# A change to a kernel

A Trainium2 kernel in raw Bass. Each change is traced through the code before it is run; then its result is given, and at the end why.

## The inputs

From the reference program:

~~~python
D_MODEL = 1024
BATCH = 1
SEQ = 256
DEPTH = 2
HEAD_DIM = 64
ROPE_THETA = 10000.0
NORM_EPS = 1e-6
GMLP_GROUPS = 4
GMLP_WIDTH = GMLP_GROUPS * HEAD_DIM
GMLP_CHUNK = 128
DIL_CONFIGS = ((128, 1), (512, 4), (2048, 16))
DIL_HEADS_PER_GROUP = 4
DIL_HEADS = DIL_HEADS_PER_GROUP * len(DIL_CONFIGS)
DIL_WIDTH = DIL_HEADS * HEAD_DIM
DIL_OUT_WIDTH = DIL_HEADS_PER_GROUP * HEAD_DIM
EVEN_IN = 2 * GMLP_WIDTH + 3 * DIL_WIDTH
EVEN_OUT = GMLP_WIDTH + DIL_OUT_WIDTH
MOBA_HEADS = 12
MOBA_WIDTH = MOBA_HEADS * HEAD_DIM
MOBA_BLOCK = 256
MOBA_TOPK = 3
MOBA_Q_CHUNK = 16
CONV_WIDTH = 256
CONV_TAPS = 3
ODD_IN = 3 * MOBA_WIDTH + 3 * CONV_WIDTH
ODD_OUT = MOBA_WIDTH + CONV_WIDTH
D_FF = 2816
N_EXPERTS = 8
TOP_K = 2
D_FF_EXPERT = 3584
N_EVEN = (DEPTH + 1) // 2
N_ODD = DEPTH // 2
kernel_name = "hybrid_gmlp_dilated_moba_shortconv_moe"
_drawn_inputs = setup_inputs
def setup_inputs(seed: int = 0) -> dict:
    key = jax.random.key(seed)
    ks = jax.random.split(key, 22)
    def nrm(k, shape, scale):
        return jax.random.normal(k, shape, jnp.float32) * scale
    def gain(k, shape):
        return 1.0 + 0.02 * jax.random.normal(k, shape, jnp.float32)
    ne, no = N_EVEN, N_ODD
    return {
        'x': nrm(ks[0], (BATCH, SEQ, D_MODEL), 1.0),
        'norm_mix': gain(ks[1], (DEPTH, D_MODEL)),
        'norm_ffn': gain(ks[2], (DEPTH, D_MODEL)),
        'w_in_ab': nrm(ks[3], (ne, D_MODEL, EVEN_IN), D_MODEL ** -0.5),
        'gmlp_v_gain': gain(ks[4], (ne, GMLP_WIDTH)),
        'gmlp_ws': nrm(ks[5], (ne, GMLP_GROUPS, GMLP_CHUNK, GMLP_CHUNK), GMLP_CHUNK ** -0.5),
        'gmlp_bs': 1.0 + 0.1 * jax.random.normal(ks[6], (ne, GMLP_GROUPS, GMLP_CHUNK), jnp.float32),
        'dil_q_gain': gain(ks[7], (ne, HEAD_DIM)),
        'dil_k_gain': gain(ks[8], (ne, HEAD_DIM)),
        'w_out_ab': nrm(ks[9], (ne, EVEN_OUT, D_MODEL), EVEN_OUT ** -0.5),
        'ffn_w_gate': nrm(ks[10], (ne, D_MODEL, D_FF), D_MODEL ** -0.5),
        'ffn_w_up': nrm(ks[11], (ne, D_MODEL, D_FF), D_MODEL ** -0.5),
        'ffn_w_down': nrm(ks[12], (ne, D_FF, D_MODEL), D_FF ** -0.5),
        'w_in_cd': nrm(ks[13], (no, D_MODEL, ODD_IN), D_MODEL ** -0.5),
        'moba_q_gain': gain(ks[14], (no, HEAD_DIM)),
        'moba_k_gain': gain(ks[15], (no, HEAD_DIM)),
        'conv_w': nrm(ks[16], (no, CONV_TAPS, CONV_WIDTH), CONV_TAPS ** -0.5),
        'w_out_cd': nrm(ks[17], (no, ODD_OUT, D_MODEL), ODD_OUT ** -0.5),
        'router_w': nrm(ks[18], (no, D_MODEL, N_EXPERTS), D_MODEL ** -0.5),
        'moe_w_gate': nrm(ks[19], (no, N_EXPERTS, D_MODEL, D_FF_EXPERT), D_MODEL ** -0.5),
        'moe_w_up': nrm(ks[20], (no, N_EXPERTS, D_MODEL, D_FF_EXPERT), D_MODEL ** -0.5),
        'moe_w_down': nrm(ks[21], (no, N_EXPERTS, D_FF_EXPERT, D_MODEL), D_FF_EXPERT ** -0.5),
    }
def setup_inputs(seed=0):
    import zlib
    import numpy as np
    out = dict(_drawn_inputs(seed))
    spreads = {}
    factors = {'gmlp_v_gain': 3.596,
     'dil_q_gain': 3.278,
     'dil_k_gain': 4.932,
     'moba_q_gain': 8.0,
     'moba_k_gain': 8.0}
    for name, (base, spread) in spreads.items():
        noise = np.random.default_rng([zlib.crc32(name.encode()), seed]).standard_normal(out[name].shape)
        drawn = base * np.exp(spread * noise) if base else spread * noise
        out[name] = __import__('jax').numpy.asarray(drawn.astype(out[name].dtype))
    for name, factor in factors.items():
        out[name] = (out[name] * factor).astype(out[name].dtype)
    return out
~~~

## The kernel

This version passes the check below. Parts that the changes do not touch are left out, as marked.

~~~python
from contextlib import ExitStack
import numpy as np
import concourse.bass as bass
from concourse import mybir
F32 = mybir.dt.float32
F32R = mybir.dt.float32r
BF16 = mybir.dt.bfloat16
I32 = mybir.dt.int32
ACT = mybir.ActivationFunctionType
ALU = mybir.AluOpType
AX = mybir.AxisListType
P = 128
SEQ, D = 256, 1024
TT = SEQ // P
KD = D // P
# ... lines 16 to 18 left out
GG = 4
# ... lines 20 to 28 left out
RING = 7
TILE = 4096
UNIT = 1024
SPLITS = 4
AHEAD = 2
SLAB = 512
# ... lines 35 to 40 left out
C_ID, C_IOTA, C_UP, C_ONE = 0, 128, 256, 384
# ... lines 42 to 44 left out
C_COLS = C_SPARE + 1
EMPTY = 1024
M_DIL0, M_DIL1, M_CAUSAL = 0, 384, 1152
M_COLS = M_CAUSAL + 256
R_MIX, R_FFN, R_BS, R_CONV = 0, 16, 32, 36
# ... lines 50 to 71 left out
    for t, base in ((0, M_DIL0), (1, M_DIL1)):
# ... lines 73 to 80 left out
def weight_stream(w_in_ab, w_out_ab, ffn_g, ffn_u, ffn_d, w_in_cd, w_out_cd):
    tiles, units = [], []
# ... lines 83 to 85 left out
    def by_rows(t):
        _, nrow, ncol = tiles[t]
        n = UNIT // ncol
        return [(t, r, n, 0, ncol) for r in range(0, nrow, n)]
    def by_columns(t):
        _, nrow, ncol = tiles[t]
# ... lines 92 to 121 left out
def decoder_trunk(nc, x, norm_mix, norm_ffn, w_in_ab, gmlp_v_gain, gmlp_ws, gmlp_bs, dil_q_gain, dil_k_gain,
                  w_out_ab, ffn_w_gate, ffn_w_up, ffn_w_down, w_in_cd, moba_q_gain, moba_k_gain, conv_w,
                  w_out_cd, router_w, moe_w_gate, moe_w_up, moe_w_down, const_f32, const_mask, out):
    tiles, units, first, widths = weight_stream(w_in_ab[0], w_out_ab[0], ffn_w_gate[0], ffn_w_up[0],
# ... lines 126 to 131 left out
    with ExitStack() as ctx:
        base = (nc.sbuf_base + 31) // 32 * 32
# ... lines 134 to 141 left out
        raw = keep("raw_ring", [RING, TILE])
        wh = keep("w_hi", [SPLITS, UNIT], F32R)
        wl = keep("w_lo", [SPLITS, UNIT], F32R)
        xres = keep("x_residual", [TT, D])
        cst = keep("const", [C_COLS])
        colpar = keep("col_params", [48])
# ... lines 148 to 153 left out
        msk = keep("masks", [M_COLS], BF16)
# ... lines 155 to 163 left out
        in_hi, in_lo = (act_hi, ffn_hi, act_hi), (act_lo, ffn_lo, act_lo)
# ... lines 165 to 167 left out
        par_rows = at("par_rows", [P], F32, R1 + 8192)
        row_src = at("row_src", [512], F32, R1 + 8192 + 512)
        ws_in = at("gmlp_ws_in", [GG, P], F32, R1 + 8192 + 512 + 2048)
# ... lines 171 to 184 left out
        c_qT = at("c_qT", [6, SEQ], F32, base + C_SLOT * TILE * 4)
        c_kT = at("c_kT", [6, SEQ], F32, base + C_SLOT * TILE * 4 + 6144)
        c_probs = [at("c_probs0", [512], F32, R1), at("c_probs1", [512], F32, R1 + 2048),
                   at("c_probs2", [512], F32, base + C_SLOT * TILE * 4 + 12288),
                   at("c_probs3", [512], F32, base + C_SLOT * TILE * 4 + 14336)]
# ... lines 190 to 200 left out
        dump = at("square_dump", [D], F32, R1 + 20480)
# ... lines 202 to 208 left out
        y = at("moe_y", [D], F32, R1 + 4096)
        y_hi = at("moe_y_hi", [D], F32R, R1 + 4096)
        y_lo = at("moe_y_lo", [D], F32R, R1 + 16384)
        xg_rows = at("xg_rows", [D], F32, R1 + 8192)
# ... lines 213 to 217 left out
        x_rows = nc.dram_tensor("x_rows", (SEQ, D), F32, kind="Internal").ap()
        sums = nc.dram_tensor("row_sums", (SEQ + P, D), F32, kind="Internal").ap()
        ps = ctx.enter_context(nc.psum_tensor("psum", [P, 8, 512], F32))
        ident = cst[:, C_ID:C_ID + P]
        def sem(name):
# ... lines 223 to 230 stand in the diff
        dve_chain, act_chain, pool_chain = sem("dve_chain"), sem("act_chain"), sem("pool_chain")
        setup_pe, ws_masked, wsT_ready = sem("setup_pe"), sem("ws_masked"), sem("wsT_ready")
        col_ready, row_ready, rope_ready = sem("col_ready"), sem("row_ready"), sem("rope_ready")
# ... lines 234 to 242 left out
        xt_done, xt_hi, xt_lo = sem("xt_done"), sem("xt_hi"), sem("xt_lo")
# ... lines 244 to 249 left out
        masks_loaded, x_rows_stored, x_rows_gathered = sem("masks_loaded"), sem("x_rows_stored"), sem("x_rows_gathered")
# ... lines 251 to 281 left out
        SS, MS, SD, RS = 0, 2, 4, 6
# ... lines 283 to 286 left out
            return small[:, c:c + HEADS]
        T_SEL, T_RANK, T_GATE, T_LG, T_MX, T_DIFF, T_EXP, T_G1, T_G2, T_DEN = 0, 16, 32, 48, 64, 80, 82, 84, 86, 88
        T_TMP, T_POS, T_OVER, T_OIDX, T_W, T_Q, T_JP, T_JG = 96, 112, 136, 144, 152, 176, 192, 216
        T_F, T_CMP, T_CMP2 = 240, 256, 384
        T_GTOK, T_GSLOT, T_SROW = 512, 516, 517
        def bank(b, cols=512):
            return ps[:, b, 0:cols]
        def raw_unit(u):
            t, r0, n, c0, w = units[u]
            _, nrow, ncol = tiles[t]
            full = raw[:, t % RING, 0:nrow * ncol].rearrange("p (k f) -> p k f", f=ncol)
            return full[:, r0:r0 + n, c0:c0 + w]
        def part(buf, u, w):
            return buf[:, u % SPLITS, :].rearrange("p (k f) -> p k f", f=w)
        def split_hi(act, u):
            if u >= U_MOE:
                return
            t, _, _, _, w = units[u]
            if u < 3:
                act.wait_ge(quarter_loaded[u], 16)
            else:
# ... lines 308 to 318 stand in the diff
        def moe_raw(i, q):
            return raw[:, i % RING, q * UNIT:(q + 1) * UNIT]
        def moe_split_hi(act, j, v):
            i, q = divmod(v, TILE // UNIT)
# ... lines 323 to 326 left out
            act.activation(wh[:, v % SPLITS, :], moe_raw(i, q), ACT.Copy).then_inc(hi_ready, 1)
        def moe_split_lo(dve, j, v):
            i, q = divmod(v, TILE // UNIT)
            dve.wait_ge(hi_ready, j * JOB_UNITS + (U_MOE + v + 1))
            dve.tensor_tensor(wl[:, v % SPLITS, :], moe_raw(i, q), wh[:, v % SPLITS, :].bitcast(F32),
                              ALU.subtract).then_inc(lo_ready, 1)
# ... lines 333 to 390 left out
        gain_rows = (R_MIX, R_FFN, R_MIX + KD, R_FFN + KD)
        k_banks = ((7, 6), (3, 2))
        xT_banks = ((2, 6), (6, 4), (2, 4))
# ... lines 394 to 396 left out
        block_slab = [s for s, w in enumerate(widths) for _ in range(w // P)]
        block_first = [sum(w // P for w in widths[:s]) for s in range(len(widths))]
        downs = [(s, c) for s, w in enumerate(widths) for c in range(w // P)]
# ... lines 400 to 408 stand in the diff
                    kind, s = job_steps[i]
                    if static_first and i == RING:
                        store_rows()
                    if static_first and i < RING:
                        sp.wait_ge(lo_ready, tile_last[T_MOE - RING + i] + 1)
                    else:
                        sp.wait_ge(lo_ready, j * JOB_UNITS + (U_MOE + (i - RING + 1) * (TILE // UNIT)))
                    if kind == "d":
                        src = moe_w_down[0, e, s * SLAB:(s + 1) * SLAB, :]
                        dst = raw[:, i % RING, :].rearrange("p (k f) -> p k f", k=4)
                    else:
                        w = moe_w_gate if kind == "g" else moe_w_up
                        src = w[0, e, :, s * SLAB:(s + 1) * SLAB]
                        dst = raw[:, i % RING, :].rearrange("p (k f) -> p k f", k=KD)
                    if len(src.shape) == 3:
                        src = src.rearrange("o (k p) f -> p (o k) f", p=P)
                    else:
                        src = src.rearrange("(k p) f -> p k f", p=P)
                    sp.dma_start(dst, src).then_inc(slot_loaded[i % RING], 16)
            def store_rows():
                sp.wait_ge(xs_rows_ready, 2)
                sp.dma_start(x_rows.rearrange("(t p) d -> p t d", p=P), xs[:, :, :]).then_inc(x_rows_stored, 16)
                sp.wait_ge(res_added, 12)
                sp.dma_start(sums[0:SEQ, :].rearrange("(t p) d -> p t d", p=P), xres[:, :, :]).then_inc(sums_begun, 16)
                sp.dma_start(sums[SEQ:SEQ + P, :], xres[:, 0, :]).then_inc(sums_begun, 16)
            for t, (src, nrow, ncol) in enumerate(tiles):
                if t >= RING:
                    sp.wait_ge(lo_ready, tile_last[t - RING] + 1)
                if t == T_MOE - 1:
                    job_loads(0, 0, True, 0, EARLY)
                    sp.wait_ge(s_done, C_O0 + C_N)
# ... lines 440 to 446 stand in the diff
                else:
                    sp.dma_start(dst, src).then_inc(slot_loaded[t % RING], 16)
                if t == 1:
                    for src, at_, n in ((dil_q_gain, B_DQ, HD), (dil_k_gain, B_DK, HD), (moba_q_gain, B_MQ, HD),
                                        (moba_k_gain, B_MK, HD), (gmlp_v_gain, B_GV, GW)):
                        sp.dma_start(row_src[0:1, at_:at_ + n], src).then_inc(rows_loaded, 16)
                    sp.dma_start(cst[:, P:C_COLS], const_f32[:, P:C_COLS]).then_inc(const_loaded, 16)
                    sp.dma_start(ws_in[:, :, :], gmlp_ws[0].rearrange("g i j -> i g j")).then_inc(ws_loaded, 16)
                    sp.dma_start(par_rows[R_FFN:R_FFN + 16, :], norm_ffn.rearrange("l (k p) -> (l k) p", p=P)).then_inc(par_loaded, 16)
                    sp.dma_start(par_rows[R_BS:R_BS + 4, :], gmlp_bs[0]).then_inc(par_loaded, 16)
                    sp.dma_start(par_rows[R_CONV:R_CONV + 6, :], conv_w[0].rearrange("t (k p) -> (t k) p", p=P)).then_inc(par_loaded, 16)
                if t == RING - 1:
                    sp.dma_start(router[:, :, :], router_w[0].rearrange("(k p) e -> p k e", p=P)).then_inc(router_loaded, 16)
            job_loads(0, 0, True, EARLY)
            with sp.Fori(1, NE - 1) as j:
                job_loads(bass.ds(j, 1), j, False)
            sp.wait_ge(meta_ready, 1)
            jobs = sp.value_load(meta[0:1, 0:1], min_val=NE, max_val=JOBS_MAX)
            with sp.Fori(NE - 1, jobs) as j:
                e = sp.value_load(meta[0:1, bass.ds(j - (NE - 2), 1)], min_val=0, max_val=NE - 1)
                job_loads(bass.ds(e, 1), j, False)
            sp.wait_ge(lo_ready, jobs * JOB_UNITS + (U_MOE - JOB_UNITS + (2 * RING + 1) * (TILE // UNIT)))
            sp.dma_start(raw[0:1, 0, 0:P], const_f32[0:1, 0:P]).then_inc(slot_loaded[0], 16)
            sp.wait_ge(sums_free, jobs)
            sp.dma_start(xres[:, :, :], sums[0:SEQ, :].rearrange("(t p) d -> p t d", p=P)).then_inc(sums_loaded, 16)
            for n in range(2 * TT):
                half, t = divmod(n, TT)
                cs = slice(half * 512, half * 512 + 512)
                sp.wait_ge(last_added, n + 1)
                sp.dma_start(out[0, t * P:(t + 1) * P, cs], xres[:, t, cs]).then_inc(out_stored, 16)
# ... lines 477 to 491 stand in the diff
                    for half in range(2):
                        lo = half * HH
                        hi = HH - lo
                        last = pool.tensor_tensor(
                            rope_t[:, 2 * n + 1, :, lo:lo + HH],
                            cst[:, C_SIN:C_SIN + TT * HD].rearrange("p (t d) -> p t d", t=TT)[:, :, lo:lo + HH],
                            gain[:, hi:hi + HH].unsqueeze(1).broadcast_to([P, TT, HH]), ALU.mult)
                    last = pool.tensor_tensor(
                        rope_t[:, 2 * n, :, :],
                        cst[:, C_COS:C_COS + TT * HD].rearrange("p (t d) -> p t d", t=TT),
# ... lines 502 to 507 left out
            v = uv[:, :, GW:2 * GW].rearrange("p t (g d) -> p t g d", g=GG)
            for t in range(TT):
                rs = small[:, HRS + t * GG:HRS + (t + 1) * GG]
                step(pool.tensor_tensor(v[:, t], v[:, t], rs.unsqueeze(2).broadcast_to([P, GG, HD]), ALU.mult))
# ... lines 512 to 548 left out
            pool.tensor_copy(count_t[:, :, :],
                             cst[:, C_UP:C_UP + 2 * P].rearrange("p (n f) -> p n f", n=2)).then_inc(count_ready, 1)
# ... lines 551 to 587 left out
        def _(pe):
            def three(out_, sh, sl, mh_, ml_, start, stop):
                pe.matmul(out_, sh, mh_, start=start, stop=False)
# ... lines 591 to 597 stand in the diff
                pe.wait_ge(par_loaded, 48)
                pe.transpose(ps[:, 6, 0:R_ROWS], par_rows[0:R_ROWS, :], cst[0:R_ROWS, 0:R_ROWS]).then_inc(setup_pe, 1)
            def setup_rows():
                pe.wait_ge(rows_loaded, 80)
                pe.wait_ge(const_loaded, 16)
                pe.matmul(bank(4), cst[0:1, C_ONE:C_ONE + P], row_src[0:1, :], start=True, stop=True).then_inc(setup_pe, 1)
            def setup_ws():
                pe.wait_ge(ws_masked, 1)
                for g in range(GG):
# ... lines 607 to 613 stand in the diff
                for kk in range(4):
                    k = 4 * half + kk
                    mm = pe.transpose(ps[:, xT_banks[n][t] + half, kk * P:(kk + 1) * P],
                                      xres[:, t, k * P:(k + 1) * P], ident)
                mm.then_inc(xt_done, 1)
            def first_tile(n, u0, later_rows):
                for tt in range(TT):
                    sl = slice(tt * P, tt * P + P)
                    for i in range(4):
# ... lines 623 to 632 stand in the diff
                            mm.then_inc(unit_used, 1)
                        if tt == 0 and i == later_rows:
                            x_T(n, 1, 0)
                            x_T(n, 1, 1)
            def spread_scale(n):
                pe.wait_ge(diag_ready, n)
                pe.matmul(ps[:, 6, 0:SEQ], cst[:, C_ONE:C_ONE + P], row_scale[:, 1, :], start=True, stop=True).then_inc(
                    row_scale_done, 1)
            def project(u0, u1, layer, c0=0):
                u, c = u0, c0
                while u < u1:
                    t = units[u][0]
                    ncol = tiles[t][2]
# ... lines 646 to 654 left out
                    while u < u1 and units[u][0] == t:
                        _, r0, n, _, w = units[u]
                        pe.wait_ge(lo_ready, u + 1)
                        for r in range(n):
                            k = r0 + r
                            for tt in range(TT):
                                sl = slice(tt * P, tt * P + P)
                                mm = three(ps[:, b + tt, 0:ncol], act_hi[:, k, sl], act_lo[:, k, sl],
                                           part(wh, u, w)[:, r, :], part(wl, u, w)[:, r, :], k == 0, k == KD - 1)
# ... lines 664 to 833 left out
            def conv_half(n):
# ... lines 835 to 837 left out
                if half == 0:
                    pe.wait_ge(lo_ready, u + 1)
# ... lines 840 to 880 left out
            def ab_unit(n, tts):
                u = first["out_ab"] + n
                pe.wait_ge(lo_ready, u + 1)
# ... lines 884 to 895 left out
            def out_first(tt):
                u = first["out_cd"]
                if tt == 0:
                    pe.wait_ge(lo_ready, u + 1)
# ... lines 900 to 913 left out
            def out_units(n0, n1):
                for n in range(n0, n1):
                    u = first["out_cd"] + n
                    pe.wait_ge(lo_ready, u + 1)
# ... lines 918 to 926 left out
            def out_last():
                for tt in range(TT):
                    for n in range(4, 8):
                        u = first["out_cd"] + n
                        k = n
                        if tt == 0:
                            pe.wait_ge(lo_ready, u + 1)
# ... lines 934 to 964 left out
            def quiet(times):
                for _ in range(times):
                    pe.matmul(bank(1, P), dump[:, 0:P], dump[:, 0:P], start=True, stop=True)
# ... lines 968 to 997 left out
            def ffn():
                first_tile(1, U_FFN, 1)
                for i in range(4):
                    u = U_FFN + 4 + i
                    _, r0, cnt, _, w = units[u]
                    pe.wait_ge(lo_ready, u + 1)
                    for tt in range(TT):
                        sl = slice(tt * P, tt * P + P)
                        for r in range(cnt):
                            k = r0 + r
                            mm = three(bank(2 + tt), ffn_hi[:, k, sl], ffn_lo[:, k, sl],
                                       part(wh, u, w)[:, r, :], part(wl, u, w)[:, r, :], k == 0, k == KD - 1)
# ... lines 1010 to 1012 left out
                for s in range(1, len(widths)):
                    for bb in range(widths[s] // P):
                        b = block_first[s] + bb
                        j = b - 4
                        for which in range(2):
# ... lines 1018 to 1021 left out
                            pe.wait_ge(lo_ready, u + 1)
                            for k in range(KD):
                                mm = three(ps[:, 2 * which + b % 2, 0:SEQ], part(wh, u, P)[:, k, :], part(wl, u, P)[:, k, :],
# ... lines 1025 to 1029 left out
                    for b in range(block_first[s - 1], min(block_first[s], nblk - 4)):
# ... lines 1031 to 1034 left out
                        pe.wait_ge(lo_ready, u + 1)
                        down(b, u, (0, 1)).then_inc(unit_used, 1)
                        u += 1
                for i in range(4):
                    pe.wait_ge(fh_lo_ready, nblk - 4 + i - 3)
                    pe.wait_ge(lo_ready, u + i + 1)
                    mm = down(nblk - 4 + i, u + i, (0,))
                mm.then_inc(sum_done, 1)
                for i in range(4):
                    down(nblk - 4 + i, u + i, (1,)).then_inc(unit_used, 1)
# ... lines 1045 to 1055 stand in the diff
            project(U_V4L, first["out_ab"], 0, 5)
            heads_T(3, 6)
            attention()
            ffn()
# ... lines 1060 to 1073 left out
            pe.matmul(bank(2), ident, cst[:, 0:512], start=True, stop=True)
# ... lines 1075 to 1081 left out
            def gather(j1):
                pe.wait_ge(x_rows_gathered, 16 * j1)
                for k in range(KD):
                    mm = pe.transpose(ps[:, 1 if k < 4 else 3, (k % 4) * P:(k % 4 + 1) * P],
                                      xg_rows[:, k * P:(k + 1) * P], ident)
# ... lines 1087 to 1103 left out
            def job(j, m):
                for v, (kind, i) in enumerate(job_steps):
# ... lines 1106 to 1114 left out
                    for q in range(4):
                        w = 4 * v + q
                        pe.wait_ge(lo_ready, j * JOB_UNITS + (U_MOE + w + 1))
# ... lines 1118 to 1128 left out
                        else:
                            b = (0 if kind == "g" else 2) + i % 2
                            for r in range(2):
                                k = 2 * q + r
                                cs = slice(r * 512, r * 512 + 512)
                                mm = three(bank(b), xg_hi[:, k, :], xg_lo[:, k, :], wh[:, w % SPLITS, cs],
                                           wl[:, w % SPLITS, cs], k == 0, k == KD - 1)
# ... lines 1136 to 1166 left out
        def _(act):
            def x_hi(n, t, half):
                act.wait_ge(xt_done, 4 * n + 2 * t + half + 1)
                for kk in range(4):
                    k = 4 * half + kk
# ... lines 1172 to 1180 stand in the diff
                if t == 1:
                    act.wait_ge(sq_act, 2 * n + 1)
                act.activation(dump[:, :], xres[:, t, :], ACT.Square, accum_out=small[:, SS + t:SS + t + 1]).then_inc(sq_act, 1)
            def row_root(n):
                act.wait_ge(ms_ready, n + 1)
                act.activation(small[:, SD:SD + 2], small[:, MS:MS + 2], ACT.Sqrt).then_inc(std_ready, 1)
            def copy_scale(n):
# ... lines 1188 to 1199 stand in the diff
                x_hi(0, 1, 1)
                row_square(0, 0)
                row_square(0, 1)
# ... lines 1203 to 1239 left out
            def evict(u_end, c, m, ncol, layer):
                b = (c % 2) * 2
                act.wait_ge(unit_used, u_end)
                dst = pqk[:, :, m * 512:m * 512 + ncol] if m < 3 else pv[:, :, (m - 3) * 512:(m - 3) * 512 + ncol]
# ... lines 1244 to 1246 left out
            def square(dst, which, r):
                at_ = which * QW + r * 6 * HD
                act.activation(dst[:, :, :], pqk[:, :, at_:at_ + 6 * HD], ACT.Square).then_inc(sq_ready, 1)
# ... lines 1250 to 1254 left out
            def project_ab():
# ... lines 1256 to 1266 left out
                act.activation(ws_t[:, :, :], ps[:, 5, :].rearrange("p (g f) -> p g f", g=GG), ACT.Copy).then_inc(wsT_ready, 1)
# ... lines 1268 to 1286 left out
                act.activation(uv[:, 1, :], bank(3), ACT.Gelu_apprx_tanh, scale=small[:, RS + 1:RS + 2]).then_inc(proj_act, 1)
# ... lines 1288 to 1296 left out
            def heads_T():
                act.wait_ge(unit_used, first["out_ab"])
                for i in (0, 3, 4):
                    which, b0 = heads_order[i]
                    act.wait_ge(qkT_done, i + 1)
                    act.activation((qT, kT)[which][:, 2 * b0:2 * b0 + 2, :],
                                   ps[:, heads_banks[i], :].rearrange("p (b f) -> p b f", b=2), ACT.Copy).then_inc(qkT_act, 1)
                evict(first["out_ab"], 5, 4, 256, 0)
                split_hi(act, first["out_ab"] + 3)
            def project_cd(u0, u1):
                u, c = u0, 0
                while u < u1:
                    t = units[u][0]
                    ncol = tiles[t][2]
# ... lines 1311 to 1334 left out
            def attention():
# ... lines 1336 to 1341 left out
                def turned(n):
# ... lines 1343 to 1348 left out
                    act.activation(probs_t[:, n % 2, 0:w],
                                   ps[:, b0:b0 + 1 + tt, :].rearrange("p b f -> p (b f)")[:, 0:w],
                                   ACT.Copy).then_inc(pT_ready, 1)
                def out_hi(t):
                    act.wait_ge(o_done, 2 * t + 2)
                    act.wait_ge(s_done, 8)
                    act.activation(act_hi[:, 2:4, t * P:(t + 1) * P], ps[:, 7 - t, 0:2 * P].rearrange("p (b f) -> p b f", b=2),
                                   ACT.Copy).then_inc(ct_hi, 1)
# ... lines 1357 to 1373 left out
            def c_heads_q():
                act.wait_ge(lo_ready, tile_last[T_MOE - 1 - RING] + 1)
                for i in range(3):
                    act.wait_ge(qkT_done, 6 + i + 1)
                    act.activation(c_qT[:, 2 * i:2 * i + 2, :], ps[:, 4 + i, :].rearrange("p (b f) -> p b f", b=2),
                                   ACT.Copy).then_inc(qkT_act, 1)
            def c_heads_k(t):
                act.wait_ge(qkT_done, 9 + 2 * t + 1)
                act.activation(c_kT[:, 0:4, t * P:(t + 1) * P], ps[:, k_banks[t][0], :].rearrange("p (b f) -> p b f", b=4),
                               ACT.Copy).then_inc(qkT_act, 1)
                act.wait_ge(qkT_done, 9 + 2 * t + 2)
                act.activation(c_kT[:, 4:6, t * P:(t + 1) * P], ps[:, k_banks[t][1], 0:2 * P].rearrange("p (b f) -> p b f", b=2),
                               ACT.Copy).then_inc(qkT_act, 1)
# ... lines 1387 to 1396 left out
            def c_turned(n):
# ... lines 1398 to 1402 left out
                act.activation(c_probs_t[:, n % 2, 0:w], ps[:, 6 + n % 2, 0:w], ACT.Copy).then_inc(pT_ready, 1)
# ... lines 1404 to 1426 left out
            def c_cat_T(r):
# ... lines 1428 to 1430 left out
                act.activation(act_hi[:, 2 * r:2 * r + 2, :], c_oT[:, 2 * r:2 * r + 2, :], ACT.Copy).then_inc(ct_hi, 1)
            def cat_T():
                act.wait_ge(ct_done, 1)
                act.wait_ge(s_done, 8)
                act.activation(act_hi[:, 0:2, :], ps[:, 6, :].rearrange("p (b f) -> p b f", b=2), ACT.Copy).then_inc(ct_hi, 1)
            def ffn():
                act.wait_ge(rstd_ready, 2)
                act.wait_ge(unit_used, U_FFN + 4)
                for t in range(TT):
                    act.activation(fh0[:, t, :], bank(t), ACT.Silu, scale=small[:, RS + t:RS + t + 1]).then_inc(silu0_ready, 1)
# ... lines 1441 to 1444 left out
                for s in range(1, len(widths) + 1):
                    if s < len(widths):
                        for bb in range(widths[s] // P):
# ... lines 1448 to 1455 left out
                            act.activation(fh_hi[:, s % 2, bb, :], fh[:, j % 2, :], ACT.Copy).then_inc(fh_hi_ready, 1)
                            if j == 0:
                                for t in range(TT):
                                    act.wait_ge(h0_done, t + 1)
                                    act.activation(fh_hi[:, 0, :, t * P:(t + 1) * P],
                                                   ps[:, 4 + t, :].rearrange("p (c f) -> p c f", c=4), ACT.Copy).then_inc(h0_hi, 1)
# ... lines 1462 to 1479 left out
            act.activation(act_hi[:, 6:8, :], conv_y[:, :, :], ACT.Copy).then_inc(ct_hi, 1)
# ... lines 1481 to 1489 left out
            def scaled(t):
                act.wait_ge(last_rstd, t + 1)
                act.wait_ge(square_done, t + 1)
                act.activation(xs[:, t, :], xres[:, t, :], ACT.Copy, scale=small[:, RS + t:RS + t + 1]).then_inc(xs_rows_ready, 1)
# ... lines 1494 to 1500 left out
            for half in range(2):
                act.wait_ge(xt_done, 15 + half)
                act.activation(raw_t[:, 4 * half:4 * half + 4, P:2 * P], ps[:, 6 + half, :].rearrange("p (k f) -> p k f", k=4),
                               ACT.Copy).then_inc(raw_ready_act, 1)
# ... lines 1505 to 1508 left out
            def first_gathered():
                for k in range(KD):
# ... lines 1511 to 1513 left out
                    ins = act.activation(xg_hi[:, k, :], ps[:, PAIR_BANKS[k // 2], (k % 2) * P:(k % 2 + 1) * P], ACT.Copy,
                                         scale=colpar[:, g:g + 1])
                    if k % 2 == 1:
                        ins.then_inc((first_pair_hi, xg_hi_ready)[k // 2 % 2], 1)
            def gathered(j1):
                for k in range(KD):
# ... lines 1520 to 1522 left out
                    ins = act.activation(xg_hi[:, k, :], ps[:, 1 if k < 4 else 3, (k % 4) * P:(k % 4 + 1) * P], ACT.Copy,
                                         scale=colpar[:, g:g + 1])
                    if k % 4 == 3:
                        ins.then_inc(xg_hi_ready, 1)
            def turned_h(j, i):
                act.wait_ge(hT_done, SLABS * j + (i + 1))
                act.activation(mh_hi[:, i % 2, :, :], ps[:, 4, :].rearrange("p (c f) -> p c f", c=4), ACT.Copy).then_inc(hT_hi, 1)
            def y_out(m):
                act.wait_ge(unit_used, m * JOB_UNITS + (U_MOE + JOB_UNITS))
                act.wait_ge(sums_free, m + 1)
                act.activation(y[:, 0:512], bank(6), ACT.Copy, scale=rt[:, T_GSLOT:T_GSLOT + 1]).then_inc(y_act, 1)
            act.wait_ge(diff_ready, 1)
            for t in range(TT):
                ins = act.activation(rt[:, T_EXP + t:T_EXP + t + 1], rt[:, T_DIFF + t:T_DIFF + t + 1], ACT.Exp,
                                     scale=small[:, RS + t:RS + t + 1])
# ... lines 1538 to 1541 left out
            def job(j, m):
# ... lines 1543 to 1545 left out
                for v, (kind, i) in enumerate(job_steps):
# ... lines 1547 to 1550 left out
                    if kind == "g":
# ... lines 1552 to 1557 left out
                        if i == 2:
                            act.wait_ge(slot_row_done, j + 1)
                            act.activation(rt[:, T_GSLOT:T_GSLOT + 1], ps[:, 5, 0:1], ACT.Copy).then_inc(gate_row_ready, 1)
# ... lines 1561 to 1569 left out
            for half in range(2):
                if half == 1:
                    act.wait_ge(unit_used, later * JOB_UNITS + (U_MOE + JOB_UNITS))
                act.activation(y_hi[:, half * 512:(half + 1) * 512], bank(6 + half), ACT.Copy,
                               scale=rt[:, T_GSLOT:T_GSLOT + 1]).then_inc(last_hi, 1)
        @block.vector
        def _(dve):
            chain = [0]
            def link(ins):
                chain[0] += 1
# ... lines 1580 to 1588 stand in the diff
                        scalar=colpar[:, g:g + 1], in1=in_hi[n][:, k, t * P:(t + 1) * P].bitcast(F32),
                        op0=ALU.mult, op1=ALU.subtract)
                    if kk % 2 == 1:
                        ins.then_inc(xt_lo, 1)
            def row_mean(n):
                dve.wait_ge(sq_act, 2 * n + 2)
                dve.tensor_scalar(small[:, MS:MS + 2], small[:, SS:SS + 2], 1.0 / D, EPS, ALU.mult,
# ... lines 1596 to 1599 left out
            def diagonal(n):
                dve.wait_ge(rstd_ready, n + 1)
                for t in range(TT):
                    ins = dve.tensor_scalar(row_scale[:, 1, t * P:(t + 1) * P], ident, small[:, RS + t:RS + t + 1], None, ALU.mult)
                ins.then_inc(diag_ready, 1)
            def begin_x():
                dve.wait_ge(setup_pe, 1)
                dve.tensor_copy(colpar[:, 0:16], ps[:, 5, 0:16]).then_inc(col_ready, 1)
# ... lines 1608 to 1615 stand in the diff
                x_lo(0, 1, 1)
                row_mean(0)
                row_inverse(0)
# ... lines 1619 to 1671 left out
            def project_ab():
# ... lines 1673 to 1675 left out
                dve.tensor_copy(colpar[:, 16:R_ROWS], ps[:, 6, 16:R_ROWS]).then_inc(col_ready, 1)
# ... lines 1677 to 1748 left out
            def attention():
# ... lines 1750 to 1771 left out
                def scale(n):
# ... lines 1773 to 1776 left out
                def out_lo(t):
                    dve.wait_ge(ct_hi, 2 + t)
                    dve.tensor_tensor(act_lo[:, 2:4, t * P:(t + 1) * P], ps[:, 7 - t, 0:2 * P].rearrange("p (b f) -> p b f", b=2),
                                      act_hi[:, 2:4, t * P:(t + 1) * P].bitcast(F32), ALU.subtract).then_inc(ct_lo, 1)
                dve.wait_ge(masks_loaded, 16)
# ... lines 1782 to 1844 left out
            def c_cat_T(r):
                dve.wait_ge(ct_hi, 4 + r)
                dve.tensor_tensor(act_lo[:, 2 * r:2 * r + 2, :], c_oT[:, 2 * r:2 * r + 2, :],
                                  act_hi[:, 2 * r:2 * r + 2, :].bitcast(F32), ALU.subtract).then_inc(ct_lo, 1)
            def conv_scaled(z, dst, scale):
                dve.wait_ge(unit_used, first["conv"] + 2 * z + 2)
                dve.tensor_tensor(dst[:, :, :], ps[:, CONV_BANK[z], :].rearrange("p (c f) -> p c f", c=2),
                                  scale.unsqueeze(1).broadcast_to([P, 2, SEQ]), ALU.mult).then_inc(cv_copied, 1)
            def c_attention():
# ... lines 1854 to 1889 left out
                dve.tensor_tensor(act_lo[:, 6:8, :], conv_y[:, :, :], act_hi[:, 6:8, :].bitcast(F32),
                                  ALU.subtract).then_inc(ct_lo, 1)
# ... lines 1892 to 2201 left out
~~~

## The check

Each version is built for the chip and then run in the instruction-level simulator with its race detector on. The run must end, and the outputs must be finite and agree with the reference within bounds. A version can fail by a data race, a semaphore race, a deadlock, NaN or inf, wrong values, a read of memory that it has not written, or a refusal by the build. The simulator fills memory that was never written with NaN and refuses most reads of bytes that still belong to an earlier tile. The race detector takes semaphore waits and drains, with what follows from them, as order. Queue order serves between TensorE's matmuls and transposes, except in the row-tile case below; on another engine it does not order a compute instruction's write after an earlier compute instruction's read, whatever the distance. It also counts as data races, when nothing orders them, two engines on one PSUM bank and 32-partition quadrant, reads included; two matmuls from different row tiles of one tiling mode into one bank and quadrant; and two Pool instructions in which different Q7 cores both read or both write the same 16 partitions, the cores being counted from each operand's start partition. A wait on an engine's compute instruction covers its earlier compute instructions. Most reads of SBUF or PSUM bytes last written under another tensor's name are refused, padding included.

## Change 1, to the kernel above

~~~diff
--- before.py
+++ after.py
@@ -223,8 +223,9 @@
             return ctx.enter_context(nc.semaphore(name))
         slot_loaded = [sem(f"slot_loaded{i}") for i in range(RING)]
         quarter_loaded = [sem(f"quarter_loaded{q}") for q in range(3)]
-        x_loaded = [sem(f"x_loaded{t}") for t in range(TT)]
-        ident_loaded, mix_loaded = sem("ident_loaded"), sem("mix_gains_loaded")
+        x_loaded, x0_half_loaded = [sem(f"x_loaded{t}") for t in range(TT)], sem("x_first_half_loaded")
+        ident_ready, mix_loaded = sem("ident_ready"), sem("mix_gains_loaded")
+        first_hi, first_lo = sem("first_half_hi"), sem("first_half_lo")
         const_loaded, par_loaded = sem("const_loaded"), sem("par_loaded")
         rows_loaded, ws_loaded, router_loaded = sem("rows_loaded"), sem("ws_loaded"), sem("router_loaded")
         hi_ready, lo_ready, unit_used = sem("hi_ready"), sem("lo_ready"), sem("unit_used")
@@ -308,11 +309,23 @@
                 act.wait_ge(slot_loaded[t % RING], 16 * (t // RING + 1))
             if u >= SPLITS:
                 act.wait_ge(unit_used, u - SPLITS + 1)
+            if u == 0:
+                act.activation(part(wh, 0, w)[:, 0, :], raw_unit(0)[:, 0, :], ACT.Copy).then_inc(first_hi, 1)
+                act.activation(part(wh, 0, w)[:, 1, :], raw_unit(0)[:, 1, :], ACT.Copy).then_inc(hi_ready, 1)
+                return
             act.activation(part(wh, u, w), raw_unit(u), ACT.Copy).then_inc(hi_ready, 1)
         def split_lo(dve, u):
             if u >= U_MOE:
                 return
             w = units[u][4]
+            if u == 0:
+                dve.wait_ge(first_hi, 1)
+                dve.tensor_tensor(part(wl, 0, w)[:, 0, :], raw_unit(0)[:, 0, :], part(wh, 0, w)[:, 0, :].bitcast(F32),
+                                  ALU.subtract).then_inc(first_lo, 1)
+                dve.wait_ge(hi_ready, 1)
+                dve.tensor_tensor(part(wl, 0, w)[:, 1, :], raw_unit(0)[:, 1, :], part(wh, 0, w)[:, 1, :].bitcast(F32),
+                                  ALU.subtract).then_inc(lo_ready, 1)
+                return
             dve.wait_ge(hi_ready, u + 1)
             dve.tensor_tensor(part(wl, u, w), raw_unit(u), part(wh, u, w).bitcast(F32),
                               ALU.subtract).then_inc(lo_ready, 1)
@@ -400,9 +413,8 @@
         block = ctx.enter_context(nc.Block())
         @block.sync
         def _(sp):
-            sp.dma_start(xres[:, 0, :], x[0, 0:P, :]).then_inc(x_loaded[0], 16)
-            sp.dma_start(par_rows[R_MIX:R_MIX + 16, :], norm_mix.rearrange("l (k p) -> (l k) p", p=P)).then_inc(mix_loaded, 16)
-            sp.dma_start(cst[:, C_ID:C_ID + P], const_f32[:, C_ID:C_ID + P]).then_inc(ident_loaded, 16)
+            sp.dma_start(xres[:, 0, 0:D // 2], x[0, 0:P, 0:D // 2]).then_inc(x0_half_loaded, 16)
+            sp.dma_start(xres[:, 0, D // 2:D], x[0, 0:P, D // 2:D]).then_inc(x_loaded[0], 16)
             EARLY = 5
             def job_loads(e, j, static_first, begin=0, stop=JOB_TILES):
                 for i in range(begin, stop):
@@ -440,7 +452,7 @@
                     sp.wait_ge(pT_done, C_O0 + 8)
                 dst = raw[:, t % RING, 0:nrow * ncol].rearrange("p (k f) -> p k f", f=ncol)
                 if t == 0:
-                    for q in range(4):
+                    for q in range(2, 4):
                         sp.dma_start(dst[:, 2 * q:2 * q + 2, :], src[:, 2 * q:2 * q + 2, :]).then_inc(
                             quarter_loaded[q] if q < 3 else slot_loaded[0], 16)
                     sp.dma_start(xres[:, 1, :], x[0, P:2 * P, :]).then_inc(x_loaded[1], 16)
@@ -477,15 +489,18 @@
             sp.wait_ge(out_stored, 16 * 2 * TT)
         @block.gpsimd
         def _(pool):
-            pool.wait_ge(ws_loaded, 16)
-            pool.affine_select(out=ws_in[:, :, :], in_=ws_in[:, :, :], compare_op=ALU.is_ge, fill=0.0, base=0,
-                               pattern=[[0, GG], [-1, P]], channel_multiplier=1).then_inc(ws_masked, 1)
-            pool.dma_start(msk[:, :], const_mask).then_inc(masks_loaded, 16)
             n = [0]
             def step(ins):
                 n[0] += 1
                 ins.then_inc(pool_chain, 1)
                 pool.wait_ge(pool_chain, n[0])
+            step(pool.memset(ident, 0.0))
+            pool.affine_select(out=ident, in_=ident, compare_op=ALU.not_equal, fill=1.0, base=0, pattern=[[-1, P]],
+                               channel_multiplier=1).then_inc(ident_ready, 1)
+            pool.wait_ge(ws_loaded, 16)
+            pool.affine_select(out=ws_in[:, :, :], in_=ws_in[:, :, :], compare_op=ALU.is_ge, fill=0.0, base=0,
+                               pattern=[[0, GG], [-1, P]], channel_multiplier=1).then_inc(ws_masked, 1)
+            pool.dma_start(msk[:, :], const_mask).then_inc(masks_loaded, 16)
             def rope_tables(gq, gk):
                 for n, g in enumerate((gq, gk)):
                     gain = rowpar[:, g:g + HD]
@@ -591,7 +606,6 @@
                 pe.matmul(out_, sh, ml_, start=False, stop=False)
                 return pe.matmul(out_, sl, mh_, start=False, stop=stop)
             def setup_mix():
-                pe.wait_ge(ident_loaded, 16)
                 pe.wait_ge(mix_loaded, 16)
                 pe.transpose(ps[:, 5, 0:16], par_rows[0:16, :], cst[0:16, 0:16]).then_inc(setup_pe, 1)
             def setup_columns():
@@ -607,7 +621,10 @@
                     mm = pe.transpose(ps[:, 5, g * P:(g + 1) * P], ws_in[:, g, :], ident)
                 mm.then_inc(setup_pe, 1)
             def x_T(n, t, half):
-                if n == 0:
+                if n == 0 and t == 0 and half == 0:
+                    pe.wait_ge(ident_ready, 1)
+                    pe.wait_ge(x0_half_loaded, 16)
+                elif n == 0:
                     pe.wait_ge(x_loaded[t], 16)
                 else:
                     pe.wait_ge(res_added, 4 * (n - 1) + 2 * t + half + 1)
@@ -623,10 +640,15 @@
                         u = u0 + i
                         _, r0, cnt, _, w = units[u]
                         if tt == 0:
-                            pe.wait_ge(lo_ready, u + 1)
+                            if u == 0:
+                                pe.wait_ge(first_lo, 1)
+                            else:
+                                pe.wait_ge(lo_ready, u + 1)
                         pe.wait_ge(xt_lo, 8 * n + 4 * tt + i + 1)
                         for r in range(cnt):
                             k = r0 + r
+                            if tt == 0 and u == 0 and r == 1:
+                                pe.wait_ge(lo_ready, 1)
                             mm = three(ps[:, tt, 0:w], in_hi[n][:, k, sl], in_lo[n][:, k, sl],
                                        part(wh, u, w)[:, r, :], part(wl, u, w)[:, r, :], k == 0, k == KD - 1)
                         if tt == 1:
@@ -1045,11 +1067,11 @@
                     if i < 2:
                         x_T(2, 0, i)
             pe.wait_ge(quiet_ready, 1)
+            quiet(8)
+            x_T(0, 0, 0)
+            setup_mix()
+            x_T(0, 0, 1)
             quiet(9)
-            setup_mix()
-            x_T(0, 0, 0)
-            x_T(0, 0, 1)
-            quiet(12)
             first_tile(0, 0, 2)
             project(4, U_V4L, 0, 1)
             heads_T(0, 3)
@@ -1172,9 +1194,11 @@
                     g = gain_rows[n] + k
                     ins = act.activation(in_hi[n][:, k, t * P:(t + 1) * P],
                                          ps[:, xT_banks[n][t] + half, kk * P:(kk + 1) * P], ACT.Copy, scale=colpar[:, g:g + 1])
-                ins.then_inc(xt_hi, 1)
+                    if kk % 2 == 1:
+                        ins.then_inc(xt_hi, 1)
             def row_square(n, t):
                 if n == 0:
+                    act.wait_ge(x0_half_loaded, 16)
                     act.wait_ge(x_loaded[t], 16)
                 else:
                     act.wait_ge(res_added, 4 * (n - 1) + 2 * t + 2)
@@ -1188,12 +1212,18 @@
                 act.wait_ge(row_scale_done, n)
                 act.activation(row_scale[:, 0, :], ps[:, 6, 0:SEQ], ACT.Copy).then_inc(row_scale_ready, 1)
             def begin_x():
+                act.dma_start(par_rows[R_MIX:R_MIX + 16, :],
+                              norm_mix.rearrange("l (k p) -> (l k) p", p=P)).then_inc(mix_loaded, 16)
+                src, nrow, ncol = tiles[0]
+                dst = raw[:, 0, 0:nrow * ncol].rearrange("p (k f) -> p k f", f=ncol)
+                for q in range(2):
+                    act.dma_start(dst[:, 2 * q:2 * q + 2, :], src[:, 2 * q:2 * q + 2, :]).then_inc(quarter_loaded[q], 16)
                 act.preload_act_table(ACT.Sqrt)
                 act.wait_ge(col_ready, 1)
                 x_hi(0, 0, 0)
                 split_hi(act, 0)
+                split_hi(act, 1)
                 x_hi(0, 0, 1)
-                split_hi(act, 1)
                 split_hi(act, 2)
                 split_hi(act, 3)
                 x_hi(0, 1, 0)
@@ -1580,9 +1610,10 @@
                 ins.then_inc(dve_chain, 1)
                 dve.wait_ge(dve_chain, chain[0])
             def x_lo(n, t, half):
-                dve.wait_ge(xt_hi, 4 * n + 2 * t + half + 1)
                 for kk in range(4):
                     k = 4 * half + kk
+                    if kk % 2 == 0:
+                        dve.wait_ge(xt_hi, 8 * n + 4 * t + 2 * half + kk // 2 + 1)
                     g = gain_rows[n] + k
                     ins = dve.scalar_tensor_tensor(
                         out=in_lo[n][:, k, t * P:(t + 1) * P], in0=ps[:, xT_banks[n][t] + half, kk * P:(kk + 1) * P],
@@ -1608,8 +1639,8 @@
                 dve.wait_ge(col_ready, 1)
                 x_lo(0, 0, 0)
                 split_lo(dve, 0)
+                split_lo(dve, 1)
                 x_lo(0, 0, 1)
-                split_lo(dve, 1)
                 split_lo(dve, 2)
                 split_lo(dve, 3)
                 x_lo(0, 1, 0)
~~~

### Trace

1. Hunks in order.
 - Semaphores: `x0_half_loaded`, `ident_ready`, `first_hi` and `first_lo` added; `ident_loaded` gone.
 - `split_hi` / `split_lo`: unit 0 is split into row 0 (`first_hi`, `first_lo`) and row 1 (`hi_ready`, `lo_ready`).
 - sync: `xres[:, 0, :]` loaded in two halves; the identity and mix-gain loads are removed; quarters 0 and 1 of tile 0 are no longer loaded there.
 - gpsimd: `ident` is built by memset and affine_select; the `ws_in` mask follows it.
 - PE: `setup_mix` loses its identity wait; `x_T` gets waits for half 0; `first_tile` waits per row of unit 0; start order is now quiet(8), x_T(0,0,0), setup_mix, x_T(0,0,1), quiet(9).
 - ACT: `x_hi` increments `xt_hi` after kk=1 and kk=3; `row_square` also waits `x0_half_loaded`; `begin_x` issues three DMAs; unit 1 is split before x_hi(0,0,1).
 - DVE: `x_lo` waits `xt_hi` per pair; the same reordering of unit 1.

2. Unit 0 split. UNIT is 1024 and the unit has two rows of 512 (`part(wh, 0, w)[:, 1, :]`, quarters of two k each). ACT writes row 0 and increments `first_hi`, then writes row 1 and increments `hi_ready` to 1. DVE reads row 0 after `first_hi` 1 and row 1 after `hi_ready` 1. The counts of `hi_ready` and `lo_ready` per unit stay at one, so `u + 1` still holds for u=1, 2, 3. Operand kinds are those of the full-width form, SBUF to SBUF.

3. PE on unit 0, tt=0: `pe.wait_ge(first_lo, 1)`, then r=0 reads wh and wl row 0. Is row 0 of wh covered? DVE's `first_lo` instruction waited for `first_hi`, so it is. For r=1, `pe.wait_ge(lo_ready, 1)` precedes the matmuls and covers both halves. At tt=1 the PE has already passed both waits. Reuse of wh slot 0 by unit 4 waits `unit_used` 1, which comes at tt=1. Closed.

4. Input loads. x_T(0,0,0) reads k=0..3, columns 0:512, after `x0_half_loaded` 16. x_T(0,0,1) reads columns 512:1024 after `x_loaded[0]` 16. `row_square(0, 0)` reads all 1024 columns after both waits. Each semaphore has one DMA, so no partial count can be mistaken for full completion. For quarters 0 and 1, ACT issues the DMAs with `quarter_loaded[q]`; `split_hi` for u < 3 waits `quarter_loaded[u]`, and quarter 3 still increments `slot_loaded[0]`. The destinations are disjoint. `src` and `dst` in ACT's `begin_x` are built from `tiles[0]` as on sync.

5. Identity. `step(pool.memset(ident, 0.0))` waits for its own completion before `affine_select`, which keeps 0 where partition − column is not 0 and fills 1 on the diagonal. Sync loads only `cst[:, P:C_COLS]`, disjoint from columns 0:128. PE waits `ident_ready` in x_T(0,0,0), and `setup_mix` stands behind it on PE, so its read of `cst[0:16, 0:16]` is ordered. DVE's `diagonal` reads `ident` long after `setup_pe` 1, whose transpose comes after PE's identity wait. The extra pool_chain step is counted by `n[0]`, and each step waits on that count. Waits on that semaphore elsewhere may be in lines left out.

6. Start order and deadlock. ACT issues the mix-gain DMA before waiting on `col_ready`. PE runs x_T(0,0,0) into bank 2, then setup_mix waits `mix_loaded`, writes bank 5 and increments `setup_pe`; DVE copies to `colpar` and increments `col_ready`; ACT proceeds. x_T(0,0,1) goes to bank 3 and quiet to bank 1. No cycle is seen. Moving split 1 forward is harmless: both engines make the same exchange, and x_hi(0,0,1) needs only `xt_done` 2.

7. The `xt_hi` counts. ACT now increments twice per call. For n=0, t=0, half=0 the values are 1 and 2; half=1 gives 3 and 4; t=1 gives 5 to 8. DVE waits `8 * n + 4 * t + 2 * half + kk // 2 + 1`: 1 at kk=0 and 2 at kk=2; the last of n=0 is 8; n=2, t=1, half=1, kk=2 gives 16+4+2+1+1 = 24, which equals 3·8. Data order for in_hi holds: DVE at kk=0,1 reads k=0,1, written before the first increment. The counts agree.

8. Do the two engines now share a PSUM bank? ACT reads `ps[:, xT_banks[n][t] + half, kk * P:(kk + 1) * P]` for kk=0..3. The bank does not depend on kk. With `xT_banks[0] = (2, 6)`, t=0 and half=0, all four reads are in bank 2, over 128 partitions. DVE's `scalar_tensor_tensor` takes in0 from the same expression, also bank 2.

9. Formerly the sole increment stood after the kk loop, so DVE's first read of bank 2 came after ACT's fourth. Now ACT's kk=1 instruction raises `xt_hi` to 1 and ACT goes straight on to kk=2 and kk=3, with no wait between. DVE's wait for 1 is met, and it reads bank 2 columns 0:256 while ACT reads bank 2 columns 256:512. Is there some other order? DVE's next wait, for `xt_hi` 2, stands before its own kk=2, after its kk=0 and kk=1 reads. ACT waits on nothing from DVE between kk=1 and kk=3. `dve.wait_ge(col_ready, 1)` precedes ACT's work altogether. Nothing orders DVE kk=0,1 against ACT kk=2,3.

10. Do disjoint columns or two reads excuse it? The Trainium skill's PSUM page says ScalarE and VectorE on the same bank and 32-partition quadrant at once collide, reads against reads and disjoint columns included, and that guarding must be per bank and quadrant. The check counts this too. By contrast the passing `first_gathered` signals pairs while spreading them over `PAIR_BANKS[k // 2]`, indexed per pair. The same overlap repeats in bank 3, in banks 6 and 7 for t=1, and for n=1 and n=2.

11. Remaining place: PE's refill of these banks. PE matmuls wait `xt_lo`, which DVE raises after its own reads; its second increment implies ACT's kk=3 is done. Waits in left-out lines that use `xt_hi` cannot be judged.

12. Weighing. The new splits, loads, identity and start order all close, with `step(...)` and `ident_ready` covering the riskiest new data. The pair-wise `xt_hi` increment leaves ACT and DVE unordered on bank 2 at the first `x_hi(0, 0, 0)` / `x_lo(0, 0, 0)`, on every schedule and before any later stage. The forecast is that the race detector reports a PSUM bank conflict there.

Verdict before the run: it fails with a data race (chance of passing: 4 in 100).

### Result

The version failed with a data race.

~~~text
PsumBankConflict: PSUM bank conflict (core 0): DVE READ(psum) and the earlier Activation READ(psum) both use PSUM bank 2, partitions 0-31, and nothing orders them: the earlier instruction is Activation instruction #7 and engine DVE is only synchronized with Activation instructions through #5.
Prior Instruction I-5083 : ACT Activation out=[dt.float32r@act_hi_66_set+768:[[2048, 128], [1, 128]]] in=[dt.float32@psum_set+1408:[[4096, 128], [1, 128]], 0, dt.float32@col_params_54_set+3:[[48, 128], [1, 1]], 0] func=ActivationFunctionType.Copy  update:S[xt_hi]++1
Current Instruction I-6592 : DVE TensorScalarPtr wait:S[xt_hi]>=1 out=[dt.float32r@act_lo_67_set:[[2048, 128], [1, 128]]] in=[dt.float32@psum_set+1024:[[4096, 128], [1, 128]], dt.float32@col_params_54_set:[[48, 128], [1, 1]], dt.float32@act_hi_66_set:[[2048, 128], [1, 128]]] op0=AluOpType.mult reverse0=False op1=AluOpType.subtract reverse1=False apply_transpose=False is_tensor_scalar_addr=False is_scalar_tensor_tensor=True is_tensor_tensor_scan=False negate_second_output=False 
~~~

## Trying a fix

Steps 8 to 10 found it: Activation #7 is kk=3 (offset 1408), and DVE holding `xt_hi` 1 covers Activation only through #5, kk=1, on bank 2. DVE must wait past the half's last read, so one increment per half returns, in every bank `x_hi` uses.

~~~diff
--- before.py
+++ after.py
@@ -1195,6 +1195,5 @@
                     ins = act.activation(in_hi[n][:, k, t * P:(t + 1) * P],
                                          ps[:, xT_banks[n][t] + half, kk * P:(kk + 1) * P], ACT.Copy, scale=colpar[:, g:g + 1])
-                    if kk % 2 == 1:
-                        ins.then_inc(xt_hi, 1)
+                ins.then_inc(xt_hi, 1)
             def row_square(n, t):
                 if n == 0:
@@ -1611,8 +1610,7 @@
                 dve.wait_ge(dve_chain, chain[0])
             def x_lo(n, t, half):
+                dve.wait_ge(xt_hi, 4 * n + 2 * t + half + 1)
                 for kk in range(4):
                     k = 4 * half + kk
-                    if kk % 2 == 0:
-                        dve.wait_ge(xt_hi, 8 * n + 4 * t + 2 * half + kk // 2 + 1)
                     g = gain_rows[n] + k
                     ins = dve.scalar_tensor_tensor(
~~~

Each half now raises `xt_hi` once, after kk=3, and `4 * n + 2 * t + half + 1` counts exactly those increments, so DVE reads a bank only after ACT has left it. The pairwise `xt_lo` counts, unit 0 split, loads and identity stay. No new cycle appears, since ACT waits for nothing from DVE inside `x_hi`. The remaining risk is a second fault in those kept parts, or a `pool_chain` wait likely hidden in left-out lines; both look small. Chance of passing: 88 in 100.

The patched version passed the check.

The run confirms that one `xt_hi` increment per half ends the conflict; it does not test the split unit 0, the Pool-built identity or the loads one by one, and the patched version was not run on a chip. The patch cures the fault and keeps those parts. It gives up the pairwise overlap of ACT and DVE in all halves. The `pool_chain` wait in the forecast was a guess at left-out lines.

## Why change 1 failed

The deciding rule is on the Trainium skill's PSUM page and in the check: two engines may not use one bank and quadrant unordered, reads included. Before the change, `dve.wait_ge(xt_hi, 4 * n + 2 * t + half + 1)` stood in front of the DVE loop and protected all of its reads. That page reports an error status and wrong data from colliding reads on trn2, so a chip would be exposed whenever the two overlap (not run).

The trace in hindsight. The forecast of the trace was right. Steps 8 and 9 decided it, and both hold. Step 7's counts recompute, but agreeing counts say nothing about which bank is still being read. The other overlaps of step 10 (bank 3, banks 6 and 7, n=1 and n=2) follow from the same lines, but no message names them; the patched version restores the whole-call handshake there too. Steps 5 and 11 left points to unprinted lines. The patched version keeps the split unit 0, the Pool-built identity and the ACT-issued loads, which settles the doubt of step 5 for the check. It does not settle that of step 11 for pairwise counts, because it returns `xt_hi` to one increment per call.

To carry over. When a handshake between two engines on PSUM is made finer, check that the part released early lies in another bank or quadrant than what the signalling engine still has to read or write, or that some other wait orders the two accesses; disjoint columns and read-only access do not help.
